# A change to a kernel

A Trainium2 kernel in raw Bass. Each change is traced through the code before it is run; then its result is given, and at the end why.

## The inputs

From the reference program:

~~~python
D_MODEL = 2048
BATCH = 1
SEQ = 256
DEPTH = 1
MLA_HEADS = 16
Q_LORA = 512
KV_LORA = 512
QK_NOPE = 128
QK_ROPE = 64
V_HEAD = 128
QK_HEAD = QK_NOPE + QK_ROPE
ROPE_THETA = 10000.0
Q_BLOCK = 128
SGU_WIDTH = D_MODEL
SGU_GROUPS = 8
SGU_GROUP_DIM = SGU_WIDTH // SGU_GROUPS
CHUNK = 128
PEER_HEADS = 8
N_KEYS = 128
N_EXPERTS = N_KEYS * N_KEYS
PEER_TOPK = 16
KEY_DIM = 128
TOKEN_BLOCK = 128
EPS = 1e-6
OFF_CQ = Q_LORA
OFF_CKV = OFF_CQ + KV_LORA
OFF_KPE = OFF_CKV + QK_ROPE
OFF_SGU = OFF_KPE + 2 * SGU_WIDTH
IN_COLS = OFF_SGU + 2 * D_MODEL
HEAD_DIM = 128
N_ATTN_HEADS = 8
ATTN_WIDTH = N_ATTN_HEADS * HEAD_DIM
MOBA_BLOCK = 256
MOBA_TOPK = 3
Q_CHUNK = 32
SSM_WIDTH = D_MODEL // 2
SSM_GROUP = 16
SSM_GROUPS = SSM_WIDTH // SSM_GROUP
SSM_STATE = 64
FFN_HIDDEN = 5632
CONV_WIDTH = 3
N_BRANCHES = 2
N_MOD = 6
IN_WIDTH = 3 * ATTN_WIDTH + SSM_WIDTH + N_BRANCHES * D_MODEL
NEG_INF = -1e30
_drawn_inputs = setup_inputs
def setup_inputs(seed=0):
    out = dict(first_inputs(seed))
    for name, value in second_inputs(seed + 1).items():
        if name != "x":
            out[name + "_2"] = value
    return out
def setup_inputs(seed=0):
    import zlib
    import numpy as np
    out = dict(_drawn_inputs(seed))
    spreads = {}
    factors = {'g_q_a': 4.303,
     'g_kv_a': 3.484,
     'sgu_ln_b': 4.538,
     'b_gate': 7.101,
     'b_mod_2': 6.229,
     'norm1_g_2': 8.0,
     'q_norm_g_2': 8.0,
     'k_norm_g_2': 8.0,
     'ssm_lambda_re_2': 64.0,
     'ssm_lambda_im_2': 64.0,
     'ssm_log_dt_2': 64.0,
     'ssm_b_re_2': 64.0,
     'ssm_b_im_2': 64.0,
     'ssm_c_re_2': 64.0,
     'ssm_c_im_2': 64.0,
     'b_glu_2': 63.957,
     'norm2_g_2': 8.0,
     'conv_b_2': 32.635}
    for name, (base, spread) in spreads.items():
        noise = np.random.default_rng([zlib.crc32(name.encode()), seed]).standard_normal(out[name].shape)
        drawn = base * np.exp(spread * noise) if base else spread * noise
        out[name] = __import__('jax').numpy.asarray(drawn.astype(out[name].dtype))
    for name, factor in factors.items():
        out[name] = (out[name] * factor).astype(out[name].dtype)
    return out
~~~

## The kernel

This version passes the check below. Parts that the changes do not touch are left out, as marked.

~~~python
import math
from contextlib import ExitStack
import numpy as np
import concourse.bass as bass
from concourse import mybir
F32 = mybir.dt.float32
F32R = mybir.dt.float32r
I32 = mybir.dt.int32
U32 = mybir.dt.uint32
ALU = mybir.AluOpType
ACT = mybir.ActivationFunctionType
AX = mybir.AxisListType.X
P = 128
S, TT = 256, 2
# ... lines 15 to 18 left out
TC, TA, TL = KD // SL, 8 // SL, 4 // SL
RAW, SPL = 8, 4
# ... lines 21 to 29 left out
NBLK = NEXP // EB
# ... lines 31 to 46 left out
FB = FFN // CH
NEG = -1e30
STREAM = [("c", 2 * TC), ("kpe", 1), ("gm", 4 * (TC + 4 * TL)), ("zv", 4 * TC), ("zu", 4 * TC), ("gb", 4 * TC),
          ("out", 4 * TC), ("pq", 4 * TC),
          ("peer", (TC + 4 * TL) * NBLK), ("in2", 16 * TC), ("abr", 3 * TA), ("glu", 2 * TA), ("abr3", TA),
          ("sbr", 4 * TA), ("out2", 4 * TC), ("ffn", (2 * TC + 4 * TL) * FB)]
BASE, _n = {}, 0
for _name, _count in STREAM:
    BASE[_name] = _n
# ... lines 56 to 109 left out
def build(nc, A, out):
    V, SC, PE_, GP = nc.vector, nc.scalar, nc.tensor, nc.gpsimd
    ctx = ExitStack()
    with ctx:
# ... lines 114 to 265 left out
        hi_ready = sem("hi_ready")
        lo_ready = sem("lo_ready")
# ... lines 268 to 338 left out
        def _(sp):
# ... lines 340 to 413 left out
            n0 = BASE["ffn"]
# ... lines 415 to 583 left out
        def _(act):
            st = Steps(act, act_step)
            def split(n0, off=0):
                if n0 >= TOTAL:
                    return
                act.wait_ge(raw_ready[n0 % RAW], 16 * (n0 // RAW + 1) + off * (16 // RAW))
                if n0 >= SPL:
                    act.wait_ge(tile_used, n0 - SPL + 1 + off)
                w = TW // 2 if n0 in ROPE_TILES else TW
                SC.copy(hi[:, n0 % SPL, 0:w], raw[:, n0 % RAW, 0:w]).then_inc(hi_ready, 1)
# ... lines 594 to 619 left out
            def evac(pair, ab, dst, func, root=None):
                act.wait_ge(tile_used, pair)
# ... lines 622 to 775 left out
            for pair in range(2):
                for ab in range(2):
                    for j in range(TC):
                        split(BASE["pq"] + (2 * pair + ab) * TC + SPL + j)
                        if j in MOD_TILES:
                            mod2_load(8 + 2 * (2 * pair + ab) + j // 4)
                        if pair + ab and j in (2, 3):
                            query_turn(2 * (2 * pair + ab) + j - 4)
                        elif pair + ab and j in (5, 6):
                            sub_scores(2 * (2 * pair + ab) + j - 7)
                        if pair + ab == 0 and j in (1, 2):
                            turn("h2", (5 + j,), xh, scale=lambda k: C("g2", k))
                        elif pair + ab == 0 and j in (3, 4):
                            act.wait_ge(acc_free[1], 2 * (PB["out"] + 2))
                            sumsq(junk3[:], X[:, j - 3], stat[:, 5 + j:6 + j])
                    if pair + ab == 0:
                        act.wait_ge(rstd_ready, 4)
                    evac(BASE["pq"] + (2 * pair + ab + 1) * TC, ab,
                         lambda t: Q[:, t, 1024 * pair + 512 * ab:1024 * pair + 512 * ab + CH], ACT.Copy, ROOT2)
# ... lines 795 to 919 left out
            for c in range(16):
                n, pair, h = BASE["in2"] + c * TC, 2 * c % 4, c - 8
# ... lines 922 to 941 left out
                if c < 2:
# ... lines 943 to 945 left out
                    SC.copy(uT[:, 4 * c:4 * c + 4].rearrange("p (a k) t -> p a (k t)", a=2),
                            ps[:, pair:pair + 2]).then_inc(acc_free[c % 2], 2)
# ... lines 948 to 958 left out
            def glu_gate(half, pair):
                act.wait_ge(tile_used, BASE["glu"] + (half + 1) * TA)
                for f in range(4):
                    k = 4 * half + f
                    SC.activation(SGT[:, k], ps[:, pair + f // 2, S * (f % 2):S * (f % 2) + S], ACT.Sigmoid,
# ... lines 964 to 1028 left out
            n0 = BASE["ffn"]
# ... lines 1030 to 1047 left out
            def act_high(b):
# ... lines 1049 to 1051 left out
                last = isinstance(b, int) and b == FB - 1
                SC.copy((Fh2 if last else Fh)[:], F32t[:]).then_inc(fh_ok, 1)
# ... lines 1054 to 1100 left out
        def _(dve):
            st = Steps(dve, dve_step)
            def split(n0, off=0):
                if n0 >= TOTAL:
                    return
                dve.wait_ge(hi_ready, n0 + 1 + off)
                w = TW // 2 if n0 in ROPE_TILES else TW
                V.tensor_tensor(lo[:, n0 % SPL, 0:w], raw[:, n0 % RAW, 0:w], hi[:, n0 % SPL, 0:w].bitcast(F32),
                                ALU.subtract).then_inc(lo_ready, 1)
# ... lines 1110 to 1182 left out
            def rope32(dst, src, tmp, nh, done=None):
                for t in range(TT):
# ... lines 1185 to 1194 left out
                    last = V.tensor_tensor(d4[:, :, 1], d4[:, :, 1], t4_, ALU.add)
                    if done is None:
                        st.link(last)
                    else:
                        last.then_inc(done, 1)
# ... lines 1200 to 1368 left out
            for pair in range(2):
                for ab in range(2):
                    c = 2 * pair + ab
# ... lines 1372 to 1383 left out
                    for t in range(TT):
                        xs = X[:, t, 1024 * pair + 512 * ab:1024 * pair + 512 * ab + CH]
# ... lines 1386 to 1561 left out
            def dve_tail(v, q, n, off, loads, mods):
                last = isinstance(v, int) and v == NBLK - 1
                if not last:
# ... lines 1565 to 1568 left out
                if not last:
# ... lines 1570 to 1744 left out
                    if c in (4, 6) and j in (3, 4):
                        norm_sums((c - 4) // 2, j - 3)
                    if c in (5, 7) and j < 4:
                        head_norm((c - 5) // 2, j % 2, j // 2)
            def attn_merge(c, n, ab):
                dve.wait_ge(tile_used, n)
                for t in range(TT):
                    m = GA[:, t, CH * c:CH * c + CH]
                    V.tensor_tensor(m, ps[:, 2 * ab + t], m, ALU.mult).then_inc(acc_free[ab], 1)
            def glu_product(half):
                dve.wait_ge(acc_free[1 - half], 2 * (PB["br"] + 2 + half))
                k = slice(4 * half, 4 * half + 4)
                V.tensor_tensor(SGT[:, k], SGT[:, k], uT[:, k], ALU.mult).then_inc(y32_ok, 1)
            def glu_low(half):
                dve.wait_ge(yg_h, half + 1)
                k = slice(4 * half, 4 * half + 4)
                V.tensor_tensor(ysl[:, k], SGT[:, k], ysh[:, k].bitcast(F32), ALU.subtract).then_inc(yg_l, 1)
            n = BASE["abr"]
            for j in range(TC):
                split(n + SPL + j)
                if j == 0:
                    head_low(7)
                    state_add(14)
                elif j == 1:
                    rotate_in(15, 0)
                elif j == 2:
                    rotate_in(15, 1)
                elif j == 3:
                    rotate_add(15)
                elif j == 4:
                    attn_merge(0, n + TA, 0)
                    scans(15, 0)
                elif j == 5:
                    scans(15, 1)
                    y_step(14)
                elif j == 6:
                    rotate_out(15, 0)
                elif j == 7:
                    rotate_out(15, 1)
            for j in range(TC, 2 * TC):
                split(n + SPL + j)
                if j == TC:
                    state_add(15)
                    attn_merge(1, n + 2 * TA, 1)
                elif j == TC + 2:
                    dve.wait_ge(yspl_h, 1)
                    V.tensor_tensor(yl[:, 0:7], uT[:, 0:7], yh[:, 0:7].bitcast(F32), ALU.subtract).then_inc(yspl_l, 1)
                elif j == TC + 3:
                    y_step(15)
                    attn_merge(2, n + 3 * TA, 0)
                elif j == TC + 5:
                    dve.wait_ge(yspl_h, 2)
                    V.tensor_tensor(yl[:, 7], uT[:, 7], yh[:, 7].bitcast(F32), ALU.subtract).then_inc(yspl_l, 1)
            for j in range(2 * TC, 3 * TC):
                split(n + SPL + j)
                if j == 2 * TC:
                    glu_product(0)
                elif j == 2 * TC + 2:
                    glu_low(0)
                elif j == 2 * TC + 4:
                    glu_product(1)
                elif j == 2 * TC + 6:
                    glu_low(1)
            attn_merge(3, n + 6 * TA, 1)
            for c in range(4):
                n, ab = BASE["sbr"] + c * TA, c % 2
                for j in range(TA):
                    split(n + SPL + j)
                    if c and j >= 2:
                        turn("merged2", (2 * c + j - 4,), m2h, m2l)
                dve.wait_ge(tile_used, n + TA)
                for t in range(TT):
                    g = (GS if c < 2 else VV)[:, t, CH * ab:CH * ab + CH]
                    V.tensor_tensor(btmp[:, t], ps[:, 2 * ab + t], g, ALU.mult).then_inc(acc_free[ab], 1)
                dve.wait_ge(acc_free[ab], 2 * (PB["br"] + 4 + c // 2))
                for t in range(TT):
                    m = GA[:, t, CH * c:CH * c + CH]
                    V.tensor_tensor(m, m, btmp[:, t], ALU.add).then_inc(br_out, 1)
            dve.wait_ge(row_in, 16)
            dve.wait_ge(x_back, 16)
# ... lines 1825 to 1831 stand in the diff
                    dve.wait_ge(tile_used, n + TC)
                    for t in range(TT):
                        c0 = 1024 * pair + 512 * ab
# ... lines 1835 to 1840 stand in the diff
                                    AX, ALU.add))
            nroot[0] += 1
            V.tensor_scalar(stat[:, ROOT4:ROOT4 + 2], stat[:, ROOT4:ROOT4 + 2], EPS, None, ALU.add).then_inc(var_ready, 1)
            assert nroot[0] == ROOTS
            dve.wait_ge(rstd_ready, nroot[0])
            for t in range(TT):
                V.tensor_scalar(dg4[:, t], ident, stat[:, ROOT4 + t:ROOT4 + t + 1], stat[:, ROOT4 + 2 + t:ROOT4 + 3 + t],
                                ALU.mult, ALU.mult).then_inc(inv_ok, 1)
            def shifted(name, n, r, row, inv):
                dve.wait_ge(turn_hi, 2 * (TBASE[name] + r) + 2)
                st.step(V.scalar_tensor_tensor(T32[:, 2 * r], inv, mcol[:, row, 2 * r:2 * r + 1], T32[:, 2 * r],
                                               ALU.mult, ALU.add))
                V.scalar_tensor_tensor(T32[:, 2 * r + 1], inv, mcol[:, row, 2 * r + 1:2 * r + 2], T32[:, 2 * r + 1],
                                       ALU.mult, ALU.add).then_inc(h_sum, 1)
            def turn_low(n, r):
                dve.wait_ge(h_high, 8 * n + r + 1)
                dve.wait_ge(h_sum, 8 * n + r + 1)
                V.tensor_tensor(xl[:, 2 * r:2 * r + 2], T32[:, 2 * r:2 * r + 2], xh[:, 2 * r:2 * r + 2].bitcast(F32),
                                ALU.subtract).then_inc(turn_lo, 1)
            n0 = BASE["ffn"]
            dve.wait_ge(inv_ps, 1)
            for r in range(4):
                shifted("h4", 0, r, 2, ps[:, 7, 0:S])
                if r:
                    turn_low(0, r - 1)
            def conv(b, half):
                for tap in range(2):
                    if tap == 0:
                        dve.wait_ge(cv_base, b * 8 + (4 * half + 4))
                    else:
                        st.wait()
                    for f in range(4):
                        q = 16 * half + 4 * f
                        d = 1 + tap
                        src = ps[:, 4 + 2 * half + f // 2, S * (f % 2):S * (f % 2) + S - d]
                        dst = cv[:, half, f, d:S]
                        ins = V.scalar_tensor_tensor(dst, src, ccol[:, q + 1 - tap:q + 2 - tap], dst,
                                                     ALU.mult, ALU.add)
                        if tap and f == 3:
                            ins.then_inc(cv_ok, 1)
                        else:
                            st.step(ins)
            def conv_cols(b):
                V.tensor_copy(ccol[:], cols[:, bass.ds(b * 32 + COFF["conv"], 32)] if not isinstance(b, int)
                              else C("conv", 32 * b, 32)).then_inc(cc_ok, 1)
                dve.wait_ge(cc_ok, b + 1)
            def product(b):
                dve.wait_ge(sil_ok, b + 1)
                dve.wait_ge(cv_ok, b * 2 + 2)
                V.tensor_tensor(F32t[:], cv[:, 0], sil[:], ALU.mult).then_inc(f32_ok, 1)
            def flow(b):
                dve.wait_ge(fh_ok, b + 1)
                dve.wait_ge(f32_ok, b + 1)
                h, l = (Fh2, Fl2) if isinstance(b, int) and b == FB - 1 else (Fh, Fl)
                V.tensor_tensor(l[:], F32t[:], h[:].bitcast(F32), ALU.subtract).then_inc(fl_ok, 1)
            def y_last(c, t, n):
                dve.wait_ge(tile_used, n)
                cs_ = slice(c * CH, (c + 1) * CH)
                acc, ys = ps[:, 2 * c + t], Y[:, t, cs_]
                if c == 3:
                    st.link(V.tensor_tensor(ytmp[:, t], acc, g2b[:, cs_], ALU.mult))
                    V.tensor_tensor(ys, ys, ytmp[:, t], ALU.add).then_inc(y_done, 1)
                else:
                    st.link(V.tensor_tensor(ys, ys, acc, ALU.add))
                    st.link(V.tensor_tensor(ys, ys, g2b[:, cs_], ALU.mult))
                    V.tensor_tensor(ys, ys, X[:, t, cs_], ALU.add).then_inc(y_done, 1)
            def y_ready(c):
                cs_ = slice(c * CH, (c + 1) * CH)
                dve.wait_ge(row_in, 32)
                dve.wait_ge(dn_out, 8 * (FB - 2))
                st.link(V.tensor_tensor(Y[:, :, cs_], Y[:, :, cs_],
                                        g2b[:, cs_].unsqueeze(1).to_broadcast([P, TT, CH]), ALU.mult))
                st.link(V.tensor_tensor(Y[:, :, cs_], Y[:, :, cs_], X[:, :, cs_], ALU.add))
            def y_add(b, c, n):
                dve.wait_ge(tile_used, n)
                if not isinstance(b, int) or b:
                    dve.wait_ge(dn_out, b * 8)
                for t in range(TT):
                    ys = Y[:, t, c * CH:(c + 1) * CH]
                    V.tensor_tensor(ys, ys, ps[:, 2 * (c % 2) + t], ALU.add).then_inc(dn_out, 1)
# ... lines 1921 to 1971 left out
        def _(pe):
# ... lines 1973 to 1996 left out
            def chunk(n0, off, tiles, ab, pair, xhi, xlo, before=None, after=None):
                if not isinstance(pair, int) or pair:
                    pe.wait_ge(acc_free[ab], pair * 2)
# ... lines 2000 to 2039 left out
            def channel_tile(n0, xhi, xlo, k0, banks, first, last):
                pe.wait_ge(lo_ready, n0 + 1)
                for k in range(SL):
                    for f in range(4):
# ... lines 2044 to 2048 left out
                        mm = PE_.matmul(acc, L, xhi[:, k0 + k], start=False, stop=last and k == SL - 1 and f % 2 == 1)
# ... lines 2050 to 2466 left out
            n0 = BASE["ffn"]
# ... lines 2468 to 2486 left out
            def down(b, c, n, off=0):
                sum_open, last = (isinstance(b, int) and b == FB - i for i in (2, 1))
                h, l = (Fh2, Fl2) if last else (Fh, Fl)
# ... lines 2490 to 2493 left out
                elif c >= 2 and not last:
                    pe.wait_ge(dn_out, b * 8 + (2 * c - 2))
                bank = 2 * c if sum_open or last else 2 * (c % 2)
                for j in range(TL):
                    if n + TL * c + j == TOTAL - 1:
                        last_tile(TOTAL - 1, h, l, SL * j, bank)
                    else:
                        tile(n + TL * c + j, off, h, l, SL * j, bank, j == 0 and not last, j == TL - 1 and not sum_open)
# ... lines 2502 to 2638 left out
~~~

## The check

Each version is built for the chip and then run in the instruction-level simulator with its race detector on. The run must end, and the outputs must be finite and agree with the reference within bounds. A version can fail by a data race, a semaphore race, a deadlock, NaN or inf, wrong values, a read of memory that it has not written, or a refusal by the build. The simulator fills memory that was never written with NaN and refuses most reads of bytes that still belong to an earlier tile. The race detector takes semaphore waits and drains, with what follows from them, as order. Queue order serves between TensorE's matmuls and transposes, except in the row-tile case below; on another engine it does not order a compute instruction's write after an earlier compute instruction's read, whatever the distance. It also counts as data races, when nothing orders them, two engines on one PSUM bank and 32-partition quadrant, reads included; two matmuls from different row tiles of one tiling mode into one bank and quadrant; and two Pool instructions in which different Q7 cores both read or both write the same 16 partitions, the cores being counted from each operand's start partition. A wait on an engine's compute instruction covers its earlier compute instructions. Most reads of SBUF or PSUM bytes last written under another tensor's name are refused, padding included.

## Change 1, to the kernel above

~~~diff
--- before.py
+++ after.py
@@ -1825,7 +1825,8 @@
             for pair in range(2):
                 for ab in range(2):
                     n = BASE["out2"] + (2 * pair + ab) * TC
-                    for j in range(TC):
+                    last = pair + ab == 3
+                    for j in range(TC - last):
                         split(n + SPL + j)
                         if pair + ab == 0 and j in (2, 3):
                             turn("merged2", (4 + j,), m2h, m2l)
@@ -1835,6 +1836,7 @@
                         st.link(V.tensor_tensor(btmp[:, t], ps[:, 2 * ab + t], g1b[:, c0:c0 + CH], ALU.mult))
                         xs = X[:, t, c0:c0 + CH]
                         V.tensor_tensor(xs, xs, btmp[:, t], ALU.add).then_inc(acc_free[ab], 1)
+            split(BASE["ffn"] + SPL - 1)
             nsq[0] += 8
             dve.wait_ge(sq_ready, nsq[0])
             st.link(V.tensor_reduce(stat[:, ROOT4:ROOT4 + 2], stat[:, PART4:PART4 + 8].rearrange("p (t c) -> p t c", t=TT),
~~~

### Trace

1. Hunk one adds a Python name `last = pair + ab == 3` in the out2 loop of the vector queue and shortens the loop to `range(TC - last)`. It touches how many times `split` runs, hence `lo`, `raw`, `hi`, `hi_ready`, `lo_ready`. Hunk two adds `split(BASE["ffn"] + SPL - 1)` after the four groups and before `dve.wait_ge(sq_ready, nsq[0])`. No new tensor, bank or shape appears.

2. Which tile does the added call name? In the group with pair 1 and ab 1, `n = BASE["out2"] + 3 * TC`. Its trip j = TC-1 splits n + SPL + TC - 1 = BASE["out2"] + 4·TC + SPL - 1. STREAM gives out2 a count of 4·TC, followed by ffn, so this is BASE["ffn"] + SPL - 1. With F = BASE["ffn"] and SPL = 4, that is tile F+3, the tile the added call names. The move is consistent only if the loop really skips it.

3. Does the loop skip it? Evaluate `last` by hand. The loops are `for pair in range(2)` and `for ab in range(2)`, giving (0,0): 0, (0,1): 1, (1,0): 1, (1,1): 2. The sum never reaches 3. `last` is False on every trip, so `TC - last` is TC each time. The group index elsewhere is written `2 * pair + ab`, which does reach 3; this expression is not that one.

4. So the vector queue now splits F+3 twice: once in the last group at j = TC-1, then once more after the final evacuation. Could the second call block? Its wait is `dve.wait_ge(hi_ready, n0 + 1 + off)`, that is F+4, already met by the first. It goes through and executes `lo[:, n0 % SPL] = raw[:, n0 % RAW] - hi[:, n0 % SPL]` with `.then_inc(lo_ready, 1)` again.

5. Count `lo_ready`. After tile F+2 it is F+3; after the first split of F+3 it is F+4; after the second it is F+5. Nothing printed skips a later split, so every later count is one too high. The tensor queue waits `pe.wait_ge(lo_ready, n0 + 1)` in `channel_tile`. For tile F+4 the threshold is F+5, now met before the vector queue has issued its split of F+4.

6. Does another wait close that? The scalar queue's split of F+4 waits `tile_used` for F+1 and then writes `hi` slot (F+4)%4; the vector split waits `hi_ready` F+5 and writes `lo` in the same slot. The tensor queue's read of `lo` in tile F+4 is preceded by the operand waits for `xl`. Those cover vector instructions up to the `turn_low` involved, and the split of F+4 needs tile F used first, which itself consumes the h4 operand. Later tiles have less cover: from there on every `lo_ready` threshold is met by the preceding tile's split. The matmul can therefore read `lo` while the subtract for its own tile is still pending, and nothing printed orders them.

7. Second split's own operands: is rewriting `lo` slot (F+3)%4 against the matmuls of F+3 a conflict? Those matmuls need h4 operands made by `shifted` and `turn_low`, which the vector queue issues after the second split, so completion of those waits covers it. That pair seems ordered. The read of `raw[:, (F+3) % 8]` is weaker: the reload for F+11 is released by conditions in the omitted sync lines, which cannot be read here. If released by `lo_ready`, it is also one early throughout.

8. Could it become a hang instead? All the waits shown are `wait_ge`, and an extra increment only meets them sooner. The last evacuation waits `tile_used` ≥ n + TC = F, and tiles to F-1 are split at or before j = TC-1-SPL. No cycle arises. A semaphore race is less fitting: `lo_ready` is incremented in these lines by the vector queue alone, in sequence, so the count is wrong but each wait is met by a fixed increment.

9. Values: a matmul that runs early would use the low part of tile n0-4, a small error or a large one depending on timing, but the unordered access is reported first. The slots were written long before, so no unwritten bytes or NaN are expected. The name `last` is local to other helpers where they use it, so the new binding does no harm there.

10. Weighing: the guard is never true, so a tile is split twice and `lo_ready` runs one ahead through the ffn stream. The fault first met is the tensor engine's read of `lo` (or the reload of `raw`) unordered with the vector subtract. The forecast is a data race.

Verdict before the run: it fails with a data race (chance of passing: 3 in 100).

### Result

The version failed with a data race.

~~~text
RaceCondition: Single-core race (core 0)
READ(raw_49) without proper synchronization with prior op WRITE(raw_49) that updates raw_ready4 to 1936, but this READ only waited on raw_ready4 >= 1920. The prior op is SDMA packets on HWDGE queue of SP (qSPDynamicHW) engines 0,1,2,3,4,5,6,7,8,9,10,11,12,13,14,15 (#976 on engine 0).
Prior Instruction I-1405 :  SP DMACopy wait:S[lo_ready]>=957 out=[dt.float32@raw_49_set+4096:[[8192, 128], [1, 1024]]] in=[dt.float32@in_w_up_set+1441792:[[1024, 128], [1, 1024]]] queue=qSPDynamicHW mode=Copy oob_is_err=True cce_op=AluOpType.bypass single_packet=False ant_dge_precooked=True  update:S[raw_ready4]+=16
Current Instruction I-11619 : DVE TensorTensor wait:S[hi_ready]>=957 out=[dt.float32r@lo_51_set:[[4096, 128], [1, 1024]]] in=[dt.float32@raw_49_set+4096:[[8192, 128], [1, 1024]], dt.float32@hi_50_set:[[4096, 128], [1, 1024]]] op=AluOpType.subtract  update:S[lo_ready]++1
~~~

## Trying a fix

Step 3 found the never-true guard and step 7 the early reload: the SP write raising `raw_ready4` to 1936, tile 964's, waited `lo_ready` >= 957, reached one split before tile 956's read of `raw`. The repair must skip the loop's last split in group 3 only.

~~~diff
--- before.py
+++ after.py
@@ -1826,5 +1826,5 @@
                 for ab in range(2):
                     n = BASE["out2"] + (2 * pair + ab) * TC
-                    last = pair + ab == 3
+                    last = 2 * pair + ab == 3
                     for j in range(TC - last):
                         split(n + SPL + j)
~~~

The guard now holds for pair 1, ab 1 alone, so the moved call is the only split of F+3 and each `lo_ready` count again names its own tile. The last evacuation needs tiles only to F-1, whose splits come earlier, so it should not block. The remaining risk is a left-out wait that relied on the old place of that split, through a count or a cycle. The printed waits show none, so a pass is expected. Chance of passing: 93 in 100.

The patched version passed the check.

The patched version passed, which confirms the guard as the fault. It was not run on a chip. The patch cures the fault, adds no wait and gives up nothing of the change. The cause's "reached one split before tile 956's read of `raw`" blurs two reads: the first split's read comes before its own `lo_ready` increment, and only the second's comes after. The reload is therefore not early.

## Why change 1 failed

The refill was on time; the second read was late. The first split of F+3 reads its raw slot and then increments `lo_ready`, and that increment is a true release of the slot. The SP engine may refill it for F+11 from then on. The second split reads the slot again with no wait on the newer load, so nothing orders the read against that load. The check's rule decides it: waits and what follows from them give the order, so a read must come before the release of its slot or wait for the refill.

Before the change, one split per tile kept each read ahead of its own release.

A chip could be harmed too. The Trainium skill's page "DMA: Bandwidth & Descriptors" makes the full semaphore count the only sign that the data has landed. If the refill has landed, `lo` for tile 956 becomes tile 964's data minus `hi` of 956. No chip run shows it.

The trace in hindsight. Steps 2, 3 and 4 decided it and hold; STREAM puts ffn directly after out2, and the message's `hi_ready` >= 957 makes F+3 tile 956, so F is 953. Step 10 puts "the tensor engine's read of `lo`" first and the reload of `raw` only in brackets; the bracketed pair is the one in the message, with the second split's read of `raw` as the late access. Step 7 came to that pair but said the reload, if released by `lo_ready`, "is also one early throughout". For F+11 it is not early, since its threshold F+4 is rightly met by the first split. Step 7 left the release condition open as an omitted line, and the message settles it as a wait on `lo_ready`. The early `lo` reads of steps 5 and 6 are likely real but unreported, and the patched version lacks them, since the extra increment is gone.

To carry over. When a loop is shortened by a computed flag and the dropped call is placed after it, evaluate the flag for every trip; if the call runs twice, check what its first increment already released, such as the refill of the buffer that the second call reads.
